# A change to a kernel

A Trainium2 kernel in Tile for eight cores. Each change is traced through the code before it is run; then its result is given, and at the end why.

## The inputs

From the reference program:

~~~python
D_MODEL = 2048
BATCH = 1
SEQ = 256
DEPTH = 1
RET_HEADS = 8
RET_DK = 128
RET_DV = 256
RET_CHUNK = 128
POOL_WINDOWS = (2, 4, 8, 16)
POOL_GROUPS = len(POOL_WINDOWS)
POOL_DIM = 1024
POOL_GDIM = POOL_DIM // POOL_GROUPS
N_BRANCH = 2
PEER_HEADS = 8
PEER_NKEYS = 128
PEER_N_EXPERTS = PEER_NKEYS * PEER_NKEYS
PEER_DKEY = 256
PEER_DHALF = PEER_DKEY // 2
PEER_TOPK = 16
PEER_BLOCK = 128
ROPE_BASE = 10000.0
EPS = 1e-6
Q_DIM = RET_HEADS * RET_DK
V_DIM = RET_HEADS * RET_DV
SPLITS = (Q_DIM, Q_DIM, V_DIM, V_DIM, POOL_DIM, N_BRANCH * D_MODEL)
IN_COLS = sum(SPLITS)
kernel_name = "hybrid_retention_pool_peer_block"
_drawn_inputs = setup_float32
def setup_float32(seed: int = 0) -> dict:
    key = jax.random.key(0)
    ks = jax.random.split(key, 16)
    f32 = jnp.float32
    nrm = lambda k, shape, scale: jax.random.normal(k, shape, f32) * scale
    return {
        "x": nrm(ks[0], (BATCH, SEQ, D_MODEL), 1.0),
        "norm1_w": 1.0 + nrm(ks[1], (DEPTH, D_MODEL), 0.02),
        "w_in": nrm(ks[2], (DEPTH, D_MODEL, IN_COLS), D_MODEL ** -0.5),
        "w_ret_o": nrm(ks[3], (DEPTH, V_DIM, D_MODEL), V_DIM ** -0.5),
        "w_pool_lin": nrm(ks[4], (DEPTH, POOL_GROUPS, POOL_GDIM, POOL_GDIM), POOL_GDIM ** -0.5),
        "pool_scale": 1.0 + nrm(ks[5], (DEPTH, POOL_DIM), 0.1),
        "w_pool_o": nrm(ks[6], (DEPTH, POOL_DIM, D_MODEL), POOL_DIM ** -0.5),
        "w_out": nrm(ks[7], (DEPTH, D_MODEL, D_MODEL), D_MODEL ** -0.5),
        "norm2_w": 1.0 + nrm(ks[8], (DEPTH, D_MODEL), 0.02),
        "peer_w_q": nrm(ks[9], (DEPTH, D_MODEL, PEER_HEADS * PEER_DKEY), D_MODEL ** -0.5),
        "peer_sub_keys": nrm(ks[10], (DEPTH, 2, PEER_NKEYS, PEER_DHALF), PEER_DHALF ** -0.5),
        "peer_u": nrm(ks[11], (DEPTH, PEER_N_EXPERTS, D_MODEL), D_MODEL ** -0.5),
        "peer_v": nrm(ks[12], (DEPTH, PEER_N_EXPERTS, D_MODEL), 0.5),
        "final_norm_w": 1.0 + nrm(ks[13], (D_MODEL,), 0.02),
    }
def setup_float32(seed=0):
    import zlib
    import numpy as np
    out = dict(_drawn_inputs(seed))
    spreads = {}
    factors = {}
    for name, (base, spread) in spreads.items():
        noise = np.random.default_rng([zlib.crc32(name.encode()), seed]).standard_normal(out[name].shape)
        drawn = base * np.exp(spread * noise) if base else spread * noise
        out[name] = __import__('jax').numpy.asarray(drawn.astype(out[name].dtype))
    for name, factor in factors.items():
        out[name] = (out[name] * factor).astype(out[name].dtype)
    return out
def setup_inputs():
    return {k: jnp.asarray(v).astype(jnp.bfloat16) for k, v in setup_float32(0).items()}
~~~

## The kernel

This version passes the check below. Lines that stand in the diff are not repeated here, as marked.

~~~python
import numpy as np
import ml_dtypes
from concourse import mybir
import concourse.bass as bass
bf = mybir.dt.bfloat16
f32 = mybir.dt.float32
u32 = mybir.dt.uint32
ACTF = mybir.ActivationFunctionType
OP = mybir.AluOpType
AX = mybir.AxisListType
R8 = ("core_a", "core_b", "hbm")
EPS = 1e-6
NS4 = 19
def input_shard_spec():
    return {
        "w_ret_o": (None, None, R8),
        "w_pool_lin": (None, ("core_a", "core_b"), None, "hbm"),
        "pool_scale": (None, R8),
        "w_pool_o": (None, None, R8),
        "w_out": (None, None, R8),
        "norm2_w": (None, R8),
        "peer_w_q": (None, None, R8),
        "peer_u": (None, R8, None),
        "peer_v": (None, R8, None),
        "final_norm_w": (R8,),
    }
def _tables():
    b16 = ml_dtypes.bfloat16
    p = np.arange(128)
    half = 64
    inv = (10000.0 ** (-np.arange(half, dtype=np.float32) / half)).astype(np.float32)
    cosT = np.zeros((128, 2, 64), np.float32)
    sinT = np.zeros((128, 2, 64), np.float32)
    for tt in range(2):
        ang = (p + 128 * tt).astype(np.float32)[:, None] * inv[None]
        cosT[:, tt] = np.cos(ang)
        sinT[:, tt] = np.sin(ang)
    ident = np.eye(128, dtype=np.float32)
    sf = np.concatenate([cosT.reshape(128, -1), sinT.reshape(128, -1), ident], 1)
    iota128 = np.tile(np.arange(128, dtype=np.float32), (128, 1))
    iota16 = np.tile(np.arange(16, dtype=np.float32), (128, 1))
    sb = np.concatenate([ident, iota128, iota16, np.ones((128, 128), np.float32)], 1).astype(b16)
    cf = np.zeros((8, 128, 384 + 256), np.float32)
    cb = np.zeros((8, 128, 384 + 64), np.float32)
    t = np.arange(256)
    for c in range(8):
        lg = np.log(1.0 - 2.0 ** (-5.0 - c))
        d0 = t[None, :] - p[:, None]
        m0 = np.where(d0 >= 0, np.exp(lg * np.maximum(d0, 0)), 0.0)
        cf[c, :, 0:256] = m0 * 128.0 ** -0.5
        cf[c, :, 256:384] = m0[:, 0:128] * 128.0 ** -0.5
        w = 2 ** (c // 2 + 1)
        cnt = np.minimum(t + 1, w)
        cf[c, :, 384:640] = (1.0 / cnt)[None]
        band = np.zeros((256, 256))
        for tq in range(256):
            lo = max(0, tq - w + 1)
            band[lo:tq + 1, tq] = 1.0
            band[tq, tq] -= cnt[tq]
        cb[c, :, 0:256] = band[0:128]
        cb[c, :, 256:384] = band[128:256, 128:256]
        for j in range(32):
            tok = 32 * c + j
            cb[c, tok % 128, 384 + (tok // 128) * 32 + j] = 1.0
    return sf.astype(np.float32), sb, cf.astype(np.float32), cb.astype(b16)
def kernel(tc, ins, outs):
    nc = tc.nc
    SP, ACT, V, PL, PE = nc.sync, nc.scalar, nc.vector, nc.gpsimd, nc.tensor
    G8 = [list(range(8))]
    sfT, sbT, cfT, cbT = _tables()
    d_sf = nc.inline_tensor(sfT, name="c_sf")
    d_sb = nc.inline_tensor(sbT, name="c_sb")
    d_cf = nc.inline_tensor(cfT, name="c_cf")
    d_cb = nc.inline_tensor(cbT, name="c_cb")
    pid = SP.partition_id()
    pida = ACT.partition_id()
    x, w_in = ins["x"], ins["w_in"]
    with tc.sbuf_pool(name="sb", bufs=1) as sb, tc.psum_pool(name="ps", bufs=1) as ps:
        def T(shape, dt, name, tag=None, bufs=None):
            kw = {}
            if bufs is not None:
                kw["bufs"] = bufs
            return sb.tile(shape, dt, name=name, tag=tag or name, **kw)
        def PB(name):
            return ps.tile([128, 512], f32, name=name, tag="big", bufs=5)
        def PTR(name):
            return ps.tile([128, 1024], bf, name=name, tag="tr", bufs=3)
        xn = T([128, 2, 2048], bf, "xn", "s8", 4)
        xv = x[0].rearrange("(a p) d -> p a d", p=128)
        SP.dma_start(out=xn[:, :, 0:1024], in_=xv[:, :, 0:1024])
        SP.dma_start(out=xn[:, :, 1024:2048], in_=xv[:, :, 1024:2048])
        sbc = T([128, 400], bf, "sbc")
        ACT.dma_start(out=sbc[:], in_=d_sb.ap()[:, 0:400])
# ... lines 94 to 114 stand in the diff
        cbc = T([128, 448], bf, "cbc")
        ACT.dma_start(out=cbc[:], in_=d_cb.ap()[bass.ds(pida, 1)].rearrange("o p f -> p (o f)"))
# ... lines 117 to 124 stand in the diff
        xo = T([128, 2, 256], bf, "xo")
# ... lines 126 to 133 stand in the diff
        def ldw8(name, key):
# ... lines 135 to 160 stand in the diff
        onesb = sbc[:, 272:400]
# ... lines 162 to 167 stand in the diff
        PL.memset(mhalf[:], -0.5)
        econ = T([128, 32], f32, "econ")
        PL.memset(econ[:], float(np.e))
        poolr = T([128, 8, 256], bf, "poolr")
        retr = T([128, 8, 512], bf, "retr")
        mixr = T([128, 8, 512], bf, "mixr")
# ... lines 174 to 186 stand in the diff
            def send(dst, src, sem, **kw):
                return cc.remote_dma_broadcast_einops(dst, src, remote_sem=sem, **kw)
            pt = PTR("pt_v")
            PE.transpose(pt[:, 0:32], vst[:], identb[0:32, 0:32])
# ... lines 191 to 196 stand in the diff
                ptv = pt[:].rearrange("p (k t) -> p k t", k=4)
                for k in range(4):
                    for tt in range(2):
                        kk = kb * 4 + k
                        PE.transpose(ptv[:, k, tt * 128:(tt + 1) * 128], xn[:, tt, kk * 128:(kk + 1) * 128], identb)
                if kb % 2 == 0:
                    V.tensor_tensor(xT[:, kb * 4:kb * 4 + 4, :], ptv, w1T[:, kb * 4:kb * 4 + 4].unsqueeze(2).to_broadcast([128, 4, 256]), OP.mult)
                else:
# ... lines 205 to 219 stand in the diff
                    V.tensor_scalar(dg[:, tt * 128:(tt + 1) * 128], identf, r[:, tt:tt + 1], None, OP.mult)
                pb = PB(name + "p")
                PE.matmul(pb[:, 0:256], lhsT=onesf[:], rhs=dg[:], start=True, stop=True)
                o = T([128, 256], f32, name)
                ACT.copy(o[:], pb[:, 0:256])
                return o
            pA = [PB(f"pA{tt}") for tt in range(2)]
            for k in range(16):
                for tt in range(2):
                    PE.matmul(pA[tt][:], lhsT=xT[:, k, tt * 128:(tt + 1) * 128], rhs=wA[k // 4][:, k % 4, :], start=(k == 0), stop=(k == 15))
            RB1 = row_bcast(rs1, "RB1")
            qk = []
            vn = []
            for tt in range(2):
                qkt = T([128, 4, 64], f32, f"qk{tt}", "f1", 8)
                ACT.activation(qkt[:], pA[tt][:, 0:256].rearrange("p (a f) -> p a f", a=4), ACTF.Copy, scale=rs1[:, tt:tt + 1])
                vt = T([128, 256], bf, f"vn{tt}")
                ACT.activation(vt[:], pA[tt][:, 256:512], ACTF.Copy, scale=rs1[:, tt:tt + 1])
                qk.append(qkt)
                vn.append(vt)
            qkT = T([128, 2, 256], bf, "qkT", "f1", 8)
            pt = PTR("pt_qk")
            for tt in range(2):
                a_ = T([128, 4, 64], f32, f"ra{tt}", "f1", 8)
                b_ = T([128, 4, 64], f32, f"rb{tt}", "f1", 8)
                o_ = T([128, 2, 2, 64], bf, f"ro{tt}", "f1", 8)
                V.tensor_tensor(a_[:], qk[tt][:], cosT[:, tt:tt + 1, :].to_broadcast([128, 4, 64]), OP.mult)
                PL.tensor_tensor(b_[:], qk[tt][:], sinT[:, tt:tt + 1, :].to_broadcast([128, 4, 64]), OP.mult)
                av = a_[:].rearrange("p (q h) f -> p q h f", q=2)
                bv = b_[:].rearrange("p (q h) f -> p q h f", q=2)
                V.tensor_tensor(o_[:, :, 0, :], av[:, :, 0, :], bv[:, :, 1, :], OP.subtract)
                V.tensor_tensor(o_[:, :, 1, :], bv[:, :, 0, :], av[:, :, 1, :], OP.add)
                for q in range(2):
                    PE.transpose(pt[:, q * 256 + tt * 128:q * 256 + tt * 128 + 128], o_[:, q].rearrange("p h f -> p (h f)"), identb)
            V.tensor_copy(qkT[:], pt[:, 0:512].rearrange("p (q t) -> p q t", q=2))
            pS = PB("pS")
            PE.matmul(pS[:, 0:256], lhsT=qkT[:, 1, 0:128], rhs=qkT[:, 0, :], start=True, stop=True)
            PE.matmul(pS[:, 256:384], lhsT=qkT[:, 1, 128:256], rhs=qkT[:, 0, 128:256], start=True, stop=True)
            sT = T([128, 384], bf, "sT", "f1", 8)
            V.tensor_tensor(sT[:], pS[:, 0:384], cfc[:, 0:384], OP.mult)
            pR = PB("pR")
            PE.matmul(pR[:, 0:256], lhsT=sT[:, 0:128], rhs=vn[0][:], start=True, stop=True)
            PE.matmul(pR[:, 256:512], lhsT=sT[:, 128:256], rhs=vn[0][:], start=True, stop=False)
            PE.matmul(pR[:, 256:512], lhsT=sT[:, 256:384], rhs=vn[1][:], start=False, stop=True)
            pB_ = [PB(f"pB{tt}") for tt in range(2)]
            for k in range(16):
                for tt in range(2):
                    PE.matmul(pB_[tt][:], lhsT=xT[:, k, tt * 128:(tt + 1) * 128], rhs=wB[k // 4][:, k % 4, :], start=(k == 0), stop=(k == 15))
            bst = T([128, 2, 6], f32, "bst")
            mv = T([128, 2, 2], f32, "mv")
            gn = T([128, 2, 256], f32, "gn", "f2", 5)
            for tt in range(2):
                V.bn_stats(bst[:, tt, :], pR[:, tt * 256:(tt + 1) * 256])
                V.bn_aggr(mv[:, tt, :], bst[:, tt, :])
            grs = T([128, 2], f32, "grs")
            PL.tensor_scalar(grs[:], mv[:, :, 1], EPS, None, OP.add)
            PL.tensor_tensor(grs[:], grs[:], mhalf[:], OP.pow)
            for tt in range(2):
                V.tensor_scalar(gn[:, tt, :], pR[:, tt * 256:(tt + 1) * 256], mv[:, tt, 0:1], grs[:, tt:tt + 1], OP.subtract, OP.mult)
            pinn = T([128, 2, 256], bf, "pinn", "f1", 8)
            sg = T([128, 2, 256], f32, "sg", "f2", 5)
# ... lines 281 to 290 stand in the diff
                PE.matmul(pP[:, j * 256 + 128:j * 256 + 256], lhsT=pinn[:, 1, j * 128:(j + 1) * 128], rhs=cbc[:, 256:384], start=False, stop=True)
            pooled = T([128, 2, 256], bf, "pooled", "f1", 8)
            V.tensor_tensor(pooled[:], pP[:].rearrange("p (j t) -> p j t", j=2), cfc[:, 384:640].unsqueeze(1).to_broadcast([128, 2, 256]), OP.mult)
            pL = PB("pL")
# ... lines 295 to 301 stand in the diff
            for j in range(2):
                for tt in range(2):
                    PE.transpose(pt[:, j * 256 + tt * 128:j * 256 + tt * 128 + 128], retn[:, tt, j * 128:(j + 1) * 128], identb)
            V.tensor_copy(retT[:], pt[:, 0:512])
# ... lines 306 to 312 stand in the diff
                for j in range(2):
# ... lines 314 to 325 stand in the diff
            ACT.copy(xoT[:], pt[:, 0:512].rearrange("p (j t) -> p j t", j=2))
            ACT.copy(skT[:], pt[:, 512:768].rearrange("p (j t) -> p j t", j=2))
            pYP = PB("pYP")
            for j in range(2):
# ... lines 330 to 360 stand in the diff
            zT = T([128, 2, 256], bf, "zT", "f1", 8)
            sq = T([128, 2, 256], bf, "sq", "f1", 8)
# ... lines 363 to 373 stand in the diff
                    PE.matmul(pQ1[:, tt:tt + 1], lhsT=sq[:, j, tt * 128:(tt + 1) * 128], rhs=onesb[:, 0:1], start=(j == 0), stop=(j == 1))
            ssp = T([128, 2], f32, "ssp")
            V.tensor_copy(ssp[:], pQ1[:, 0:2])
            n3 += send(z2r[:], ssp[:], S[3], repeat=AG)
            cc.wait_inc(S[3], n3, acquire=[zr[:], z2r[:]])
            ss2 = T([128, 2], f32, "ss2")
            V.tensor_reduce(ss2[:], z2r[:].rearrange("p r t -> p t r"), AX.X, OP.add)
            rs2 = rstd_of(ss2[:], "rs2")
            x1n = T([128, 2, 256], f32, "x1n")
            pt1 = PB("pt1")
# ... lines 384 to 396 stand in the diff
            for tt in range(2):
                for a in range(2):
                    o = (tt * 2 + a) * 128
                    PE.matmul(psc[:, o:o + 128], lhsT=qT[:, a, tt * 128:(tt + 1) * 128], rhs=skT[:, a, :], start=True, stop=True)
            s_sb = T([128, 2, 2, 128], f32, "s_sb", "f2", 5)
            for tt in range(2):
                ACT.activation(s_sb[:, tt], psc[:, tt * 256:(tt + 1) * 256].rearrange("p (a k) -> p a k", a=2), ACTF.Copy, scale=rs2[:, tt:tt + 1])
            gA = T([128, 16, 256], bf, "gA", "s8", 4)
            def ustep(i2):
                pa = PB(f"pU{i2}")
# ... lines 407 to 413 stand in the diff
            vals = T([128, 2, 2, 16], f32, "vals")
            idx = T([128, 2, 2, 16], u32, "idx")
            msg = T([128, 2, 3, 16], bf, "msg")
            best = T([128, 2, 16], f32, "best")
            pos = T([128, 2, 16], u32, "pos")
            NEG = -3.0e38
            for tt in range(2):
                for a in range(2):
                    s2 = T([128, 128], f32, f"s2_{tt}{a}", "s2", 2)
                    V.max(vals[:, tt, a, 0:8], s_sb[:, tt, a, :])
                    V.max_index(idx[:, tt, a, 0:8], vals[:, tt, a, 0:8], s_sb[:, tt, a, :])
                    V.match_replace(s2[:], vals[:, tt, a, 0:8], s_sb[:, tt, a, :], NEG)
                    V.max(vals[:, tt, a, 8:16], s2[:])
                    V.max_index(idx[:, tt, a, 8:16], vals[:, tt, a, 8:16], s2[:])
                cand = T([128, 16, 16], f32, f"cand{tt}", "cand", 1)
                cand2 = T([128, 256], f32, f"cand2{tt}", "cand2", 1)
                V.tensor_tensor(cand[:], vals[:, tt, 0, :].unsqueeze(2).to_broadcast([128, 16, 16]), vals[:, tt, 1, :].unsqueeze(1).to_broadcast([128, 16, 16]), OP.add)
                cf_ = cand[:].rearrange("p a b -> p (a b)")
                V.max(best[:, tt, 0:8], cf_)
                V.max_index(pos[:, tt, 0:8], best[:, tt, 0:8], cf_)
                V.match_replace(cand2[:], best[:, tt, 0:8], cf_, NEG)
                V.max(best[:, tt, 8:16], cand2[:])
                V.max_index(pos[:, tt, 8:16], best[:, tt, 8:16], cand2[:])
            idxb = T([128, 2, 2, 16], bf, "idxb")
            V.tensor_copy(idxb[:], idx[:])
            pab = T([128, 2, 2, 16], u32, "pab")
            V.tensor_scalar(pab[:, :, 0, :], pos[:], 4, None, OP.logical_shift_right)
            V.tensor_scalar(pab[:, :, 1, :], pos[:], 15, None, OP.bitwise_and)
            pabb = T([128, 2, 2, 16], bf, "pabb")
            V.tensor_copy(pabb[:], pab[:])
            eq = T([128, 4, 16, 16], bf, "eq", "f2", 5)
            V.tensor_tensor(eq[:], pabb[:].rearrange("p t a k -> p (t a) k").unsqueeze(3).to_broadcast([128, 4, 16, 16]), iota16.unsqueeze(1).unsqueeze(1).to_broadcast([128, 4, 16, 16]), OP.is_equal)
            V.tensor_tensor(eq[:], eq[:], idxb[:].rearrange("p t a k -> p (t a) k").unsqueeze(2).to_broadcast([128, 4, 16, 16]), OP.mult)
            with nc.allow_low_precision("indices below 128 are exact in bf16"):
                V.tensor_reduce(msg[:, :, 0:2, :], eq[:].rearrange("p (t a) k c -> p t a k c", t=2), AX.X, OP.add)
            eg = T([128, 2, 16], f32, "eg")
            es = T([128, 2], f32, "es")
            V.tensor_tensor(eg[:], best[:], best[:, :, 0:1].to_broadcast([128, 2, 16]), OP.subtract)
            PL.tensor_tensor(eg[:], econ[:].rearrange("p (t k) -> p t k", t=2), eg[:], OP.pow)
            V.tensor_reduce(es[:], eg[:], AX.X, OP.add)
            er = T([128, 2], f32, "er")
            V.reciprocal(er[:], es[:])
            V.tensor_tensor(msg[:, :, 2, :], eg[:], er[:].unsqueeze(2).to_broadcast([128, 2, 16]), OP.mult)
            n4 = send(msgr[:], msg[:].rearrange("p t c k -> p (t c k)"), S[4], repeat=AG)
            cc.wait_inc(S[4], n4, acquire=[msgr[:]])
            for i in range(4, 8):
                utrans(i)
            for i2 in range(3):
                ustep(i2)
            for i in range(8, 12):
                utrans(i)
            psel = PB("psel")
            mvr = T([128, 6, 8, 16], bf, "mvr")
            V.tensor_copy(mvr[:], msgr[:].rearrange("p r (g k) -> p g r k", g=6))
            for c in range(3):
                for tt in range(2):
                    PE.matmul(psel[:, c * 32:(c + 1) * 32], lhsT=mvr[:, tt * 3 + c].rearrange("p r k -> p (r k)"), rhs=cbc[:, 384 + tt * 32:384 + tt * 32 + 32], start=(tt == 0), stop=(tt == 1))
            sel = T([128, 3, 32, 2], bf, "sel")
            V.tensor_copy(sel[:], psel[:, 0:96].rearrange("p (c t) -> p c t", c=3).unsqueeze(3).to_broadcast([128, 3, 32, 2]))
            OI = T([128, 32, 128], bf, "OI", "s8", 4)
            OJ = T([128, 32, 128], bf, "OJ", "s8", 4)
            def pairb(c, lo, n):
                return sel[:, c, lo:lo + n, :].unsqueeze(2).to_broadcast([128, n, 64, 2])
            def v4(t, lo, n):
                return t[:, lo:lo + n, :].rearrange("p t (a b) -> p t a b", b=2)
            iop = iota128.rearrange("p (a b) -> p a b", b=2).unsqueeze(1)
            gs = T([128, 8, 512], bf, "gs", "s8", 4)
            gsv = gs[:].rearrange("p s (i t) -> p (s i) t", i=16)
            for lo in range(0, 32, 8):
                n = 8
                V.tensor_tensor(v4(OI, lo, n), iop.to_broadcast([128, n, 64, 2]), pairb(0, lo, n), OP.is_equal)
                V.tensor_tensor(v4(OI, lo, n), v4(OI, lo, n), pairb(2, lo, n), OP.mult)
                V.tensor_tensor(v4(OJ, lo, n), iop.to_broadcast([128, n, 64, 2]), pairb(1, lo, n), OP.is_equal)
                for tb in range(lo, lo + n, 4):
                    pg = PB(f"pg{tb}")
                    for t in range(4):
                        PE.matmul(pg[:, t * 128:(t + 1) * 128], lhsT=OJ[:, tb + t, :], rhs=OI[:, tb + t, :], start=True, stop=True)
                    ACT.copy(gsv[:, :, tb:tb + 4].rearrange("p i t -> p t i"), pg[:].rearrange("p (t i) -> p t i", t=4))
            n5 = send(retr[:], gs[:], S[5], rearrange=A2A)
            cc.wait_inc(S[5], n5, acquire=[retr[:]])
            for i2 in range(3, 6):
# ... lines 495 to 500 stand in the diff
            Grv = retr[:].rearrange("p r (i t) -> p i r t", i=16)
            for ib in range(0, 16, 2):
                for i in range(ib, ib + 2):
                    V.tensor_tensor(W[:, i].rearrange("p (r t) -> p r t", r=8), gA[:, i].rearrange("p (r t) -> p r t", r=8), Grv[:, i], OP.mult)
# ... lines 505 to 566 stand in the diff
~~~

## The check

Each version is built for the chip and then run in the instruction-level simulator with its race detector on. The run must end, and the outputs must be finite and agree with the reference within bounds. A version can fail by a data race, a semaphore race, a deadlock, NaN or inf, wrong values, a read of memory that it has not written, or a refusal by the build. The simulator fills memory that was never written with NaN and refuses most reads of bytes that still belong to an earlier tile. Tile gives a tile its slot at its first write; tiles of one tag take their slots in the order in which the code first writes them, while other ready work may be reordered; a deadlock over slots is found when the kernel is built.

## Change 1, to the kernel above

~~~diff
--- before.py
+++ after.py
@@ -94,21 +94,30 @@
         vst = T([32, 128], bf, "vst")
         V.memset(vst[:], 0.0)
         ACT.dma_start(out=vst[0:16, :], in_=ins["norm1_w"][0].rearrange("(k p) -> k p", p=128))
-        ACT.dma_start(out=vst[16:18, :], in_=ins["norm2_w"][0].rearrange("(k p) -> k p", p=128))
-        ACT.dma_start(out=vst[18:19, :], in_=ins["pool_scale"][0].rearrange("(k p) -> k p", p=128))
+        n2b = T([128, 2], bf, "n2b")
+        ACT.dma_start(out=n2b[:], in_=ins["norm2_w"][0].rearrange("(p j) -> p j", j=2))
+        ACT.dma_start(out=vst[16:17, :], in_=ins["pool_scale"][0].rearrange("(k p) -> k p", p=128))
         sfc = T([128, 384], f32, "sfc")
         ACT.dma_start(out=sfc[:], in_=d_sf.ap())
+        chain = []
+        def bulk(insts, depth):
+            names = [i.ins.name for i in insts]
+            if len(chain) >= depth:
+                for b in insts:
+                    for n in chain[-depth]:
+                        tc.add_manual_dep(b.ins, n, mybir.DependencyInfo(mybir.DependencyClass.Sync, mybir.DependencyReason.DATA), reason="load depth")
+            chain.append(names)
         def W4(name):
             return T([128, 4, 512], bf, name, "s4", NS4)
         def ldw(dst, off, width, kq, nk):
             src = w_in[0, kq * 128:(kq + nk) * 128, bass.ds(off, width)]
-            SP.dma_start(out=dst, in_=src.rearrange("(k p) c -> p k c", p=128))
+            return SP.dma_start(out=dst, in_=src.rearrange("(k p) c -> p k c", p=128))
         wA, wB, wC = [], [], []
         for kq in range(0, 16, 4):
             t = W4(f"wA{kq}")
-            ldw(t[:, :, 0:128], pid * 128, 128, kq, 4)
-            ldw(t[:, :, 128:256], pid * 128 + 1024, 128, kq, 4)
-            ldw(t[:, :, 256:512], pid * 256 + 2048, 256, kq, 4)
+            bulk([ldw(t[:, :, 0:128], pid * 128, 128, kq, 4),
+                  ldw(t[:, :, 128:256], pid * 128 + 1024, 128, kq, 4),
+                  ldw(t[:, :, 256:512], pid * 256 + 2048, 256, kq, 4)], 4)
             wA.append(t)
         cfc = T([128, 640], f32, "cfc")
         ACT.dma_start(out=cfc[:], in_=d_cf.ap()[bass.ds(pida, 1)].rearrange("o p f -> p (o f)"))
@@ -117,8 +126,8 @@
         pgrp = pid // 2
         for kq in range(0, 16, 4):
             t = W4(f"wB{kq}")
-            ldw(t[:, :, 0:256], pid * 256 + 4096, 256, kq, 4)
-            ldw(t[:, :, 256:512], pgrp * 256 + 6144, 256, kq, 4)
+            bulk([ldw(t[:, :, 0:256], pid * 256 + 4096, 256, kq, 4),
+                  ldw(t[:, :, 256:512], pgrp * 256 + 6144, 256, kq, 4)], 4)
             wB.append(t)
         wlin = T([128, 2, 128], bf, "wlin")
         SP.dma_start(out=wlin[:], in_=ins["w_pool_lin"][0, 0].rearrange("(k p) c -> p k c", p=128))
@@ -126,8 +135,8 @@
         SP.dma_start(out=xo[:], in_=x[0, :, bass.ds(pid * 256, 256)].rearrange("(a p) d -> p a d", p=128))
         for kq in range(0, 16, 4):
             t = W4(f"wC{kq}")
-            ldw(t[:, :, 0:256], pid * 256 + 7168, 256, kq, 4)
-            ldw(t[:, :, 256:512], pid * 256 + 9216, 256, kq, 4)
+            bulk([ldw(t[:, :, 0:256], pid * 256 + 7168, 256, kq, 4),
+                  ldw(t[:, :, 256:512], pid * 256 + 9216, 256, kq, 4)], 3)
             wC.append(t)
         skn = T([128, 2, 128], bf, "skn")
         SP.dma_start(out=skn[:], in_=ins["peer_sub_keys"][0].rearrange("a k d -> k a d"))
@@ -135,26 +144,27 @@
             r = []
             for h in range(2):
                 t = T([128, 8, 256], bf, f"{name}{h}", "s4", NS4)
-                SP.dma_start(out=t[:], in_=ins[key][0, h * 1024:(h + 1) * 1024].rearrange("(k p) c -> p k c", p=128))
+                bulk([SP.dma_start(out=t[:], in_=ins[key][0, h * 1024:(h + 1) * 1024].rearrange("(k p) c -> p k c", p=128))], 3)
                 r.append(t)
             return r
         wpo = T([128, 8, 256], bf, "wpo", "s4", NS4)
-        SP.dma_start(out=wpo[:], in_=ins["w_pool_o"][0].rearrange("(k p) c -> p k c", p=128))
+        bulk([SP.dma_start(out=wpo[:], in_=ins["w_pool_o"][0].rearrange("(k p) c -> p k c", p=128))], 3)
         wro = ldw8("wro", "w_ret_o")
         wou = ldw8("wou", "w_out")
-        wqq = ldw8("wqq", "peer_w_q")
+        wqq = []
+        wqv = ins["peer_w_q"][0].rearrange("(r g i j) c -> r i g (j c)", r=8, g=8, j=2)
+        for h in range(2):
+            t = T([128, 4, 512], bf, f"wqq{h}", "s4", NS4)
+            bulk([SP.dma_start(out=t[16 * r:16 * r + 16], in_=wqv[r, :, h * 4:h * 4 + 4, :]) for r in range(8)], 3)
+            wqq.append(t)
         wf = T([128, 256], bf, "wf")
         SP.dma_start(out=wf[:], in_=ins["final_norm_w"][:].unsqueeze(0).to_broadcast([128, 256]))
         ur = []
         for i in range(16):
-            t = T([128, 2048], bf, f"ur{i}", "s4", NS4)
-            SP.dma_start(out=t[:], in_=ins["peer_u"][0, i * 128:(i + 1) * 128, :])
+            t = T([128, 4, 512], bf, f"ur{i}", "raw", 3)
+            uv_ = ins["peer_u"][0, i * 128:(i + 1) * 128, :].rearrange("(m j) (a d) -> a j m d", m=4, a=4)
+            bulk([SP.dma_start(out=t[32 * a:32 * a + 32], in_=uv_[a]) for a in range(4)], 3)
             ur.append(t)
-        vv = []
-        for i in range(16):
-            t = T([128, 2048], bf, f"vv{i}", "s4", NS4)
-            SP.dma_start(out=t[:], in_=ins["peer_v"][0, i * 128:(i + 1) * 128, :])
-            vv.append(t)
         identb = sbc[:, 0:128]
         iota128 = sbc[:, 128:256]
         iota16 = sbc[:, 256:272]
@@ -162,6 +172,9 @@
         cosT = sfc[:, 0:128].rearrange("p (a f) -> p a f", a=2)
         sinT = sfc[:, 128:256].rearrange("p (a f) -> p a f", a=2)
         identf = sfc[:, 256:384]
+        warm = T([1, 2], f32, "warm")
+        PL.memset(warm[:], 0.0)
+        ACT.activation(warm[:, 1:2], warm[:, 0:1], ACTF.Gelu)
         onesf = T([128, 128], f32, "onesf")
         PL.memset(onesf[:], 1.0)
         mhalf = T([128, 2], f32, "mhalf")
@@ -174,13 +187,13 @@
         zr = T([128, 8, 512], bf, "zr")
         z2r = T([128, 8, 2], f32, "z2r")
         msgr = T([128, 8, 96], bf, "msgr")
-        yr2 = T([128, 2, 8, 128], bf, "yr2")
-        yr = [poolr[:].rearrange("p r f -> p (r f)").rearrange("p (q r f) -> p q r f", q=2, r=8)[:, q] for q in range(2)]
-        yr += [yr2[:, q] for q in range(2)]
-        xr = mixr[:].rearrange("p r f -> p (r f)").rearrange("p (q r f) -> p q r f", q=4, r=8)
-        sr = T([128, 8, 2], f32, "sr")
+        yr2 = T([128, 4, 8, 64], bf, "yr2")
+        xr = mixr[:].rearrange("p r f -> p (r f)")
+        xr0 = xr[:, 0:2048].rearrange("p (r f) -> p r f", r=8)
+        xr1 = xr[:, 2048:4096].rearrange("p (q r f) -> p q r f", q=4, r=8)
+        sr = T([128, 2, 8], f32, "sr")
         outsh = [poolr[:], retr[:], mixr[:], zr[:], z2r[:], msgr[:], yr2[:], sr[:]]
-        with tc.collective(replica_groups=G8, shared_outs=outsh, sems=8) as cc:
+        with tc.collective(replica_groups=G8, shared_outs=outsh, sems=16) as cc:
             S = cc.sems
             AG = "R p f -> S p R f"
             A2A = "R p S f -> S p R f"
@@ -191,6 +204,8 @@
             vT = T([128, 32], f32, "vT")
             V.tensor_copy(vT[:], pt[:, 0:32])
             w1T = vT[:, 0:16]
+            n2T = T([128, 2], f32, "n2T")
+            V.tensor_copy(n2T[:], n2b[:])
             xT = T([128, 16, 256], bf, "xT", "s8", 4)
             for kb in range(4):
                 pt = PTR(f"pt_x{kb}")
@@ -205,15 +220,17 @@
                     for k in range(4):
                         ACT.activation(xT[:, kb * 4 + k, :], ptv[:, k, :], ACTF.Copy, scale=w1T[:, kb * 4 + k:kb * 4 + k + 1])
             ss1 = T([128, 2], f32, "ss1")
-            junk = T([128, 2048], bf, "junk", "uT", 4)
+            junk = T([128, 2048], bf, "junk", "s8", 4)
             for tt in range(2):
                 ACT.activation(junk[:], xn[:, tt, :], ACTF.Square, accum_out=ss1[:, tt:tt + 1])
             def rstd_of(ss, name):
                 r = T([128, ss.shape[1]], f32, name)
                 PL.tensor_scalar(r[:], ss, 1.0 / 2048, EPS, OP.mult, OP.add)
-                PL.tensor_tensor(r[:], r[:], mhalf[:], OP.pow)
+                PL.tensor_tensor(r[:], r[:], mhalf[:, 0:ss.shape[1]], OP.pow)
                 return r
             rs1 = rstd_of(ss1[:], "rs1")
+            hs1 = T([128, 2], f32, "hs1")
+            PL.tensor_scalar(hs1[:], rs1[:], 0.5, None, OP.mult)
             def row_bcast(r, name):
                 dg = T([128, 256], f32, name + "d", "rbd", 1)
                 for tt in range(2):
@@ -281,10 +298,10 @@
             gr = T([128, 2, 256], f32, "gr", "f2", 5)
             for tt in range(2):
                 ACT.activation(pinn[:, tt, :], pB_[tt][:, 256:512], ACTF.Copy, scale=rs1[:, tt:tt + 1])
-                ACT.activation(sg[:, tt, :], pB_[tt][:, 0:256], ACTF.Sigmoid, scale=rs1[:, tt:tt + 1])
-                V.scalar_tensor_tensor(gr[:, tt, :], pB_[tt][:, 0:256], rs1[:, tt:tt + 1], gn[:, tt, :], OP.mult, OP.mult)
+                ACT.activation(sg[:, tt, :], pB_[tt][:, 0:256], ACTF.Tanh, scale=hs1[:, tt:tt + 1])
+                V.scalar_tensor_tensor(gr[:, tt, :], pB_[tt][:, 0:256], hs1[:, tt:tt + 1], gn[:, tt, :], OP.mult, OP.mult)
             retn = T([128, 2, 256], bf, "retn", "f1", 8)
-            V.tensor_tensor(retn[:], gr[:], sg[:], OP.mult)
+            V.scalar_tensor_tensor(retn[:], sg[:], 1.0, gr[:], OP.add, OP.mult)
             pP = PB("pP")
             for j in range(2):
                 PE.matmul(pP[:, j * 256:j * 256 + 256], lhsT=pinn[:, 0, j * 128:(j + 1) * 128], rhs=cbc[:, 0:256], start=True, stop=False)
@@ -295,7 +312,7 @@
             for j in range(2):
                 PE.matmul(pL[:, 0:256], lhsT=wlin[:, j, :], rhs=pooled[:, j, :], start=(j == 0), stop=(j == 1))
             pls = T([128, 256], bf, "pls", "f1", 8)
-            ACT.activation(pls[:], pL[:, 0:256], ACTF.Copy, scale=vT[:, 18:19])
+            ACT.activation(pls[:], pL[:, 0:256], ACTF.Copy, scale=vT[:, 16:17])
             n0 = send(poolr[:], pls[:], S[0], repeat=AG)
             retT = T([128, 512], bf, "retT", "f1", 8)
             pt = PTR("pt_ret")
@@ -306,7 +323,7 @@
             n1 = send(retr[:], retT[:], S[1], repeat=AG)
             cc.wait_inc(S[0], n0, acquire=[poolr[:]])
             cc.wait_inc(S[1], n1, acquire=[retr[:]])
-            gts = T([128, 4, 256], f32, "gts", "uT", 4)
+            gts = T([128, 4, 256], f32, "gts", "s8", 4)
             gsig = gts
             for half in range(2):
                 pC = PB(f"pC{half}")
@@ -314,12 +331,12 @@
                     for k in range(16):
                         PE.matmul(pC[:, j * 256:(j + 1) * 256], lhsT=wC[k // 4][:, k % 4, half * 256 + j * 128:half * 256 + j * 128 + 128], rhs=xT[:, k, :], start=(k == 0), stop=(k == 15))
                 V.tensor_tensor(gts[:, half * 2:half * 2 + 2, :], pC[:].rearrange("p (j t) -> p j t", j=2), RB1[:].unsqueeze(1).to_broadcast([128, 2, 256]), OP.mult)
-                ACT.activation(gsig[:, half * 2:half * 2 + 2, :], gts[:, half * 2:half * 2 + 2, :], ACTF.Sigmoid)
+                ACT.activation(gsig[:, half * 2:half * 2 + 2, :], gts[:, half * 2:half * 2 + 2, :], ACTF.Tanh, scale=0.5)
             xoT = T([128, 2, 256], bf, "xoT")
             pt = PTR("pt_xo")
             for j in range(2):
                 for tt in range(2):
-                    PE.transpose(pt[:, j * 256 + tt * 128:j * 256 + tt * 128 + 128], xo[:, tt, j * 128:(j + 1) * 128], identb)
+                    PE.transpose(pt[:, j * 256 + tt * 128:j * 256 + tt * 128 + 128], xo[:, tt, :].rearrange("p (c s) -> p s c", s=2)[:, j, :], identb)
             skT = T([128, 2, 128], f32, "skT")
             for a in range(2):
                 PE.transpose(pt[:, 512 + a * 128:640 + a * 128], skn[:, a, :], identb)
@@ -330,31 +347,24 @@
                 for k in range(8):
                     PE.matmul(pYP[:, j * 256:(j + 1) * 256], lhsT=wpo[:, k, j * 128:(j + 1) * 128], rhs=poolr[:, k, :], start=(k == 0), stop=(k == 7))
             mp = T([128, 2, 256], f32, "mp", "f2", 5)
-            V.tensor_tensor(mp[:], pYP[:].rearrange("p (j t) -> p j t", j=2), gsig[:, 2:4, :], OP.mult)
+            V.scalar_tensor_tensor(mp[:], gsig[:, 2:4, :], 1.0, pYP[:].rearrange("p (j t) -> p j t", j=2), OP.add, OP.mult)
             mixT = T([128, 512], bf, "mixT", "f1", 8)
             m1 = T([128, 2, 256], f32, "m1", "f2", 5)
             pYR = [PB(f"pYR{j}") for j in range(2)]
             for j in range(2):
                 for k in range(16):
                     PE.matmul(pYR[j][:, 0:256], lhsT=wro[k // 8][:, k % 8, j * 128:(j + 1) * 128], rhs=retr[:, k // 2, (k % 2) * 256:(k % 2) * 256 + 256], start=(k == 0), stop=(k == 15))
-                V.tensor_tensor(m1[:, j, :], pYR[j][:, 0:256], gsig[:, j, :], OP.mult)
+                V.scalar_tensor_tensor(m1[:, j, :], gsig[:, j, :], 1.0, pYR[j][:, 0:256], OP.add, OP.mult)
                 V.tensor_tensor(mixT[:, j * 256:(j + 1) * 256], m1[:, j, :], mp[:, j, :], OP.add)
             n2 = send(mixr[:], mixT[:], S[2], repeat=AG)
             cc.wait_inc(S[2], n2, acquire=[mixr[:]])
             uT = [None] * 16
             def utrans(i):
-                t = T([128, 16, 128], bf, f"uT{i}", "uT", 4)
-                for hh in range(2):
-                    pt = PTR(f"pt_u{i}_{hh}")
-                    for k in range(8):
-                        kk = hh * 8 + k
-                        PE.transpose(pt[:, k * 128:(k + 1) * 128], ur[i][:, kk * 128:(kk + 1) * 128], identb)
-                    dst = t[:, hh * 8:hh * 8 + 8, :].rearrange("p k e -> p (k e)")
-                    if hh == 0:
-                        V.tensor_copy(dst, pt[:])
-                    else:
-                        ACT.copy(dst, pt[:])
-                uT[i] = t
+                t = T([128, 8, 4, 32], f32, f"uT{i}", "s4", NS4)
+                src = ur[i][:].bitcast(f32).rearrange("p m (h f i) -> p m f h i", h=2, f=8)
+                for m in range(4):
+                    V.transpose(t[:, :, m, :], src[:, m])
+                uT[i] = t[:].rearrange("p f m j -> p (f m j)").bitcast(bf).rearrange("p (f e s) -> p f s e", f=8, s=2)
             for i in range(4):
                 utrans(i)
             x1T = T([128, 2, 256], f32, "x1T")
@@ -363,11 +373,11 @@
             for j in range(2):
                 pX = PB(f"pX{j}")
                 for k in range(16):
-                    PE.matmul(pX[:, 0:256], lhsT=wou[k // 8][:, k % 8, j * 128:(j + 1) * 128], rhs=mixr[:, k // 2, (k % 2) * 256:(k % 2) * 256 + 256], start=(k == 0), stop=(k == 15))
-                V.tensor_tensor(x1T[:, j, :], pX[:, 0:256], xoT[:, j, :], OP.add)
-                V.tensor_scalar(zT[:, j, :], x1T[:, j, :], vT[:, 16 + j:17 + j], None, OP.mult)
+                    PE.matmul(pX[:, 0:256], lhsT=wou[k // 8][:, k % 8, :].rearrange("p (c s) -> p s c", s=2)[:, j, :], rhs=mixr[:, k // 2, (k % 2) * 256:(k % 2) * 256 + 256], start=(k == 0), stop=(k == 15))
+                V.scalar_tensor_tensor(x1T[:, j, :], pX[:, 0:256], 0.5, xoT[:, j, :], OP.mult, OP.add)
+                V.tensor_scalar(zT[:, j, :], x1T[:, j, :], n2T[:, j:j + 1], None, OP.mult)
                 ACT.activation(sq[:, j, :], x1T[:, j, :], ACTF.Square)
-            n3 = send(zr[:], zT[:].rearrange("p j t -> p (j t)"), S[3], repeat=AG)
+            n3 = send(zr[:].rearrange("p r f -> p (r f)"), zT[:].rearrange("p j t -> p (j t)"), S[3], repeat="R (g i) f -> S (R i) (g f)", sizes={"g": 8})
             pQ1 = PB("pSS")
             for tt in range(2):
                 for j in range(2):
@@ -384,13 +394,13 @@
             for tt in range(2):
                 for j in range(2):
                     PE.transpose(pt1[:, tt * 256 + j * 128:tt * 256 + j * 128 + 128], x1T[:, j, tt * 128:(tt + 1) * 128], identf)
-            ACT.copy(x1n[:], pt1[:].rearrange("p (a d) -> p a d", a=2))
+            ACT.copy(x1n[:].rearrange("p a (c s) -> p a s c", s=2), pt1[:].rearrange("p (a s c) -> p a s c", a=2, s=2))
             zk = lambda k: zr[:, k // 2, (k % 2) * 256:(k % 2) * 256 + 256]
             qT = T([128, 2, 256], f32, "qT", "f2", 5)
             for a in range(2):
                 pq = PB(f"pq{a}")
                 for k in range(16):
-                    PE.matmul(pq[:, 0:256], lhsT=wqq[k // 8][:, k % 8, a * 128:(a + 1) * 128], rhs=zk(k), start=(k == 0), stop=(k == 15))
+                    PE.matmul(pq[:, 0:256], lhsT=wqq[k // 8][:, (k // 2) % 4, (k % 2) * 256 + a * 128:(k % 2) * 256 + a * 128 + 128], rhs=zk(k), start=(k == 0), stop=(k == 15))
                 ACT.copy(qT[:, a, :], pq[:, 0:256])
             RB2 = row_bcast(rs2, "RB2")
             psc = PB("psc")
@@ -407,7 +417,7 @@
                 for h in range(2):
                     i = i2 * 2 + h
                     for k in range(16):
-                        PE.matmul(pa[:, h * 256:(h + 1) * 256], lhsT=uT[i][:, k, :], rhs=zk(k), start=(k == 0), stop=(k == 15))
+                        PE.matmul(pa[:, h * 256:(h + 1) * 256], lhsT=uT[i][:, k // 2, k % 2, :], rhs=zk(k), start=(k == 0), stop=(k == 15))
                 a1 = T([128, 2, 256], f32, f"a1_{i2}", "f2", 5)
                 V.tensor_tensor(a1[:], pa[:].rearrange("p (h t) -> p h t", h=2), RB2[:].unsqueeze(1).to_broadcast([128, 2, 256]), OP.mult)
                 ACT.activation(gA[:, i2 * 2:i2 * 2 + 2, :], a1[:], ACTF.Gelu)
@@ -495,6 +505,11 @@
                 ustep(i2)
             for i in range(12, 16):
                 utrans(i)
+            vv = []
+            for i in range(16):
+                t = T([128, 2048], bf, f"vv{i}", "s4", NS4)
+                bulk([SP.dma_start(out=t[:], in_=ins["peer_v"][0, i * 128:(i + 1) * 128, :])], 3)
+                vv.append(t)
             for i2 in range(6, 8):
                 ustep(i2)
             W = T([128, 16, 256], bf, "W", "s8", 4)
@@ -505,62 +520,71 @@
             def vmm(pY, tt, q, i):
                 rv = vv[i][:].rearrange("p (r q c) -> p r q c", r=8, q=4)[:, :, q, :]
                 PE.matmul(pY[:].rearrange("p (r c) -> p r c", r=8), lhsT=W[:, i, tt * 128:(tt + 1) * 128], rhs=rv, start=(i == 0), stop=(i == 15))
-            ysall = T([128, 4, 8, 2, 64], bf, "ysall", "s8", 4)
-            ys = [ysall[:, q] for q in range(4)]
-            ny = 0
-            def evac(pY, tt, q):
-                src = pY[:].rearrange("p (r c) -> p r c", r=8)
+            ys0 = T([128, 8, 256], bf, "ys0", "s4", NS4)
+            ys1 = T([128, 4, 8, 64], bf, "ys1", "s4", NS4)
+            x2 = T([128, 2, 256], f32, "x2")
+            xw = T([128, 2, 256], bf, "xw")
+            ssq = T([128, 2, 4], f32, "ssq")
+            sso = T([128, 2], f32, "sso")
+            ot = T([128, 2, 2048], bf, "ot", "s8", 4)
+            ov = outs[0][0].rearrange("(a p) d -> p a d", p=128)
+            def reduce_part(src, tt, lo, n, slot):
+                ysum = T([128, 256], f32, f"ysum{tt}{lo}", "ysum", 2)
+                V.tensor_reduce(ysum[:, 0:n], src, AX.X, OP.add)
+                V.tensor_tensor(x2[:, tt, lo:lo + n], ysum[:, 0:n], x1n[:, tt, lo:lo + n], OP.add)
+                V.tensor_tensor(xw[:, tt, lo:lo + n], x2[:, tt, lo:lo + n], wf[:, lo:lo + n], OP.mult)
+                j = T([128, 256], bf, f"sqj{tt}{lo}", "sqj", 2)
+                ACT.activation(j[:, 0:n], x2[:, tt, lo:lo + n], ACTF.Square, accum_out=ssq[:, tt, slot:slot + 1])
+            def final(tt):
+                ss3 = T([128, 1], f32, f"ss3{tt}")
+                V.tensor_reduce(ss3[:], sr[:, tt, :], AX.X, OP.add)
+                rs3 = rstd_of(ss3[:], f"rs3{tt}")
                 if tt == 0:
-                    V.tensor_copy(ys[q][:, :, tt, :], src)
+                    V.tensor_scalar(ot[:, 0, :], xr[:, 0:2048], rs3[:, 0:1], None, OP.mult)
+                    SP.dma_start(out=ov[:, 0, :], in_=ot[:, 0, :])
                 else:
-                    ACT.copy(ys[q][:, :, tt, :], src)
-            x2 = T([128, 4, 2, 64], f32, "x2")
-            xw = T([128, 4, 2, 64], bf, "xw")
-            sqj = T([128, 2, 64], bf, "sqj", "sqj", 2)
-            ssq = T([128, 2, 4], f32, "ssq")
-            def ysend(q, sem):
-                return send(yr[q], ys[q].rearrange("p s t c -> p s (t c)"), sem, rearrange=A2A)
-            def yred(q):
-                ysum = T([128, 128], f32, f"ysum{q}", "ysum", 2)
-                V.tensor_reduce(ysum[:], yr[q].rearrange("p r f -> p f r"), AX.X, OP.add)
-                V.tensor_tensor(x2[:, q], ysum[:].rearrange("p (t c) -> p t c", t=2), x1n[:, :, q * 64:(q + 1) * 64], OP.add)
-                for tt in range(2):
-                    j = T([128, 64], bf, f"sqj{q}{tt}", "sqj", 2)
-                    ACT.activation(j[:], x2[:, q, tt, :], ACTF.Square, accum_out=ssq[:, tt, q:q + 1])
-                V.tensor_tensor(xw[:, q], x2[:, q], wf[:, q * 64:(q + 1) * 64].unsqueeze(1).to_broadcast([128, 2, 64]), OP.mult)
-                return send(xr[:, q], xw[:, q].rearrange("p t c -> p (t c)"), S[7], repeat=AG)
+                    for h in range(2):
+                        dst = ot[:, 1, :].rearrange("p (r q c) -> p q r c", r=8, q=4)[:, :, h * 4:h * 4 + 4, :]
+                        if h == 0:
+                            V.tensor_scalar(dst, xr1[:, :, h * 4:h * 4 + 4, :], rs3[:, 0:1], None, OP.mult)
+                        else:
+                            for q in range(4):
+                                ACT.activation(dst[:, q], xr1[:, q, h * 4:h * 4 + 4, :], ACTF.Copy, scale=rs3[:, 0:1])
+                        SP.dma_start(out=ov[:, 1, h * 1024:(h + 1) * 1024], in_=ot[:, 1, h * 1024:(h + 1) * 1024])
             p4 = [PB(f"pY{n}") for n in range(4)]
             for i in range(16):
-                for q in range(2):
-                    for tt in range(2):
-                        vmm(p4[q * 2 + tt], tt, q, i)
-            nA = 0
-            for q in range(2):
-                for tt in range(2):
-                    evac(p4[q * 2 + tt], tt, q)
-                nA += ysend(q, S[6])
-            for q in range(2, 4):
-                for tt in range(2):
-                    pY = PB(f"pY{q}{tt}")
-                    for i in range(16):
-                        vmm(pY, tt, q, i)
-                    evac(pY, tt, q)
-                nA += ysend(q, S[6])
-            cc.wait_inc(S[6], nA, acquire=[poolr[:], yr2[:]])
-            nx = 0
+                for q in range(4):
+                    vmm(p4[q], 0, q, i)
             for q in range(4):
-                nx += yred(q)
-            sso = T([128, 2], f32, "sso")
-            V.tensor_reduce(sso[:], ssq[:], AX.X, OP.add)
-            nx += send(sr[:], sso[:], S[7], repeat=AG)
-            cc.wait_inc(S[7], nx, acquire=[mixr[:], sr[:]])
-        ss3 = T([128, 2], f32, "ss3")
-        V.tensor_reduce(ss3[:], sr[:].rearrange("p r t -> p t r"), AX.X, OP.add)
-        rs3 = rstd_of(ss3[:], "rs3")
-        ot = T([128, 2, 2048], bf, "ot", "s8", 4)
-        ov = outs[0][0].rearrange("(a p) d -> p a d", p=128)
-        xrv = xr.rearrange("p q r (t c) -> p t r q c", t=2)
-        for tt in range(2):
-            dst = ot[:, tt, :].rearrange("p (r q c) -> p r q c", r=8, q=4)
-            V.tensor_scalar(dst, xrv[:, tt], rs3[:, tt:tt + 1], None, OP.mult)
-            SP.dma_start(out=ov[:, tt, :], in_=ot[:, tt, :])
+                (V.tensor_copy if q % 2 else ACT.copy)(ys0[:, :, q * 64:(q + 1) * 64], p4[q][:].rearrange("p (r c) -> p r c", r=8))
+            n6 = send(poolr[:], ys0[:], S[6], rearrange=A2A)
+            cc.wait_inc(S[6], n6, acquire=[poolr[:]])
+            def vq(q):
+                pY = PB(f"pY1{q}")
+                for i in range(16):
+                    vmm(pY, 1, q, i)
+                pv = pY[:].rearrange("p (r c) -> p r c", r=8)
+                ACT.copy(ys1[:, q, 0:4], pv[:, 0:4])
+                V.tensor_copy(ys1[:, q, 4:8], pv[:, 4:8])
+                n = send(yr2[:, q], ys1[:, q], S[8 + q], rearrange=A2A)
+                cc.wait_inc(S[8 + q], n, acquire=[yr2[:, q]])
+            def r1(q):
+                reduce_part(yr2[:, q].rearrange("p r f -> p f r"), 1, q * 64, 64, q)
+                return send(xr1[:, q], xw[:, 1, q * 64:(q + 1) * 64], S[7], repeat=AG)
+            vq(0)
+            reduce_part(poolr[:].rearrange("p r f -> p f r"), 0, 0, 256, 0)
+            n12 = send(xr0, xw[:, 0, :], S[12], repeat=AG)
+            n12 += send(sr[:, 0, :].unsqueeze(2), ssq[:, 0, 0:1], S[12], repeat=AG)
+            cc.wait_inc(S[12], n12, acquire=[xr0, sr[:, 0, :]])
+            vq(1)
+            nx = r1(0)
+            final(0)
+            vq(2)
+            nx += r1(1)
+            vq(3)
+            nx += r1(2)
+            nx += r1(3)
+            V.tensor_reduce(sso[:, 1:2], ssq[:, 1, :], AX.X, OP.add)
+            nx += send(sr[:, 1, :].unsqueeze(2), sso[:, 1:2], S[7], repeat=AG)
+            cc.wait_inc(S[7], nx, acquire=[xr[:, 2048:4096], sr[:, 1, :]])
+            final(1)
~~~

### Trace

**Step 1. The diff in order.**
- `vst` loses two rows, `pool_scale` moves to row 16, and `n2b` is new.
- `bulk` adds Sync edges between loads. `wqq` gets a new layout. `ur` moves to tag "raw" (3 slots). The `vv` loads move behind `utrans(15)`.
- `warm`, `n2T` and `hs1` are new. `yr2`, `xr0`, `xr1` and `sr` are recut, and `sems` becomes 16.
- `junk` and `gts` move from "uT" to "s8". Sigmoid becomes Tanh with halves folded in.
- `utrans` becomes a 32x32 `V.transpose` of fp32 pairs into "s4". `zr`, `x1T`, `xoT` and `x1n` get interleaved channels.
- The tail is split by `tt`, with semaphores 6, 7, 8 to 11 and 12.

**Step 2. Small vectors.** The `pool_scale` shard is 1024/8 = 128 values, so it fills one row, `vst[16:17]`. The memset covers all 32 rows, and the reader is now `vT[:, 16:17]`. `n2b` holds channel 2p+j, and `n2T` is copied whole before `n2T[:, j:j+1]` is read. `warm` is memset before the activation reads it. These agree.

**Step 3. Do the gates keep their value?** sigmoid(x) = 0.5(1 + tanh(x/2)). `sg` is tanh(hs1·pB) and `gr` is pB·hs1·gn, where hs1 = rs1/2. Then `retn` = (sg+1)·gr carries the half. In the mix, `(gsig+1)*pYP` and `(gsig+1)*pYR` are each doubled, and `pX*0.5 + xoT` halves their sum once. Each `scalar_tensor_tensor` has at most one PSUM tensor, which the Trainium skill's PSUM page requires of a VectorE instruction.

**Step 4. Which channel sits on which partition?**
- `wou` columns `(c s) -> s c`, index j, give x1T[p, j] = local channel 2p+j. `xo` uses the same view and `n2b` agrees.
- The send pattern `"R (g i) f -> S (R i) (g f)"` with g=8 has i=16. Receiver partition 16R+i, free g·512+j·256+t, holds d = 256R+32g+2i+j.
- `zk(k)` reads g=k//2, j=k%2.
- `wqq` rows `(r g i j)` give the same d on partition 16r+i. The tile index is k//8 = g//4, the middle index (k//2)%4, the column (k%2)·256+a·128. At k=0 this is (0, 0, 0); at k=9, tile 1, index 0, offset 256; at k=15, tile 1, index 3, offset 256. They match, and eight 16-row loads fill all 128 partitions.

The source side regroups partitions, and the DMA page warns against partition steps in later dims. How the send helper splits this is not printed, so that part stays open.

**Step 5. `utrans`.** `uv_` puts u[m·32+j, a·512+d'] at partition 32a+j. As fp32 a row has 256 pairs, split h=2, f=8, i=16. For one m, each f block is 32 wide over (h, i). Transposing in 32x32 blocks gives t[32a+16h+i, f, m, j] = pair h·128+f·16+i of quarter a, so d = 512a+256h+32f+2i+s. With R = 2a+h this is 256R+32f+2i+s, the `zr` order.

The bf16 view `(f e s) -> f s e` has e = 32m+j, the expert row, so psum partitions stay natural. All m from 0 to 3 are written, so nothing is unwritten. Does fp32 damage the pairs? The high half is a finite bf16 weight, so no pair is a NaN pattern. The skill gives the 32x32 block limit but does not state the rule for 4-byte elements; that remains a risk.

**Step 6. Slots of "s4" and "raw".** First writes: wA, wB, wC 12, wpo 1, wro 2, wou 2, wqq 2 = 19 = `NS4`. Then uT0 to uT15 reuse wA, wB, wC, wpo, wro0, wro1 and wou0, all read by matmuls placed earlier than the corresponding `utrans`. vv0 to vv2 take wou1 and wqq. vv3 takes uT0, freed by `ustep(0)`. vv15 takes uT12, freed by `ustep(6)`, which needs no `vv`. ys0 and ys1 take uT13 and uT14. All tiles are 4096 bytes.

In "raw", ur3 waits for `utrans(0)`, which needs ur0 and the wA0 slot. ur15 waits for `utrans(12)`. The `vv` loads come last of the loads on SP, so nothing needed by `utrans` sits behind them. No cycle.

**Step 7. `bulk` edges.** ur0 gets an edge to wou1, ur1 to the eight wqq0 loads, ur3 to ur0. Each name is an earlier load, so if `from_inst` is the waiter the edges point backwards in code and agree with slot order. The opposite meaning would close a cycle; the edge is placed on the later instruction by name, which fits the waiter reading.

**Step 8. "s8" and space.** Order: xn, xT, junk, gts, gA, OI, OJ, gs, W, ot. gA takes a slot after xn or junk ends, and OI, OJ, gs take those of junk, xT, gts, all dead by then. W and ot follow OI and OJ. "uT" frees 16384 bytes and "raw" takes 12288; `ysum` and `sqj` add under 2 KiB, so space does not grow.

**Step 9. Remote overwrites.** `poolr` is rewritten by `ys0`, sent after W. W needs `retr` from every core, which needs every core's msg, which lies behind its `pYP`. `mixr` is rewritten by `xr0`, sent after S[6] has every core's ys0; each core's `pX` came before its zr, hence before that. `yr2`, `sr` and the two halves of `mixr` are each written once by the tail.

**Step 10. Semaphores.** S[6] carries one send, S[8] to S[11] one each, S[12] two sends with one wait on the total, and S[7] five sends (four r1, one sr) with one wait on the total. Every wait follows its core's own send, so cores cannot wait in a ring. The highest index is 12 of 16.

**Step 11. Tail values.** ys0[r, 64q+c] is d = 256r+64q+c, and `x1n` was written through `(c s) -> s c`, so its channels are natural. xr0 is (r, 256), already natural; xr1[q, r, c] goes through the `(r q c)` view of `ot`, halves h covering r from 0 to 3 and 4 to 7. Slots 0 to 3 of ssq[:, 1] are written before the sum; only slot 0 of ssq[:, 0] is read. `mhalf[:, 0:1]` fits the one-column `ss3`. p4 holds four "big" banks, and pY10 takes the fifth.

**Step 12. Weighing.** No fault is found. The riskiest new access is the matmul of `uT[i][:, k // 2, k % 2, :]` against `zk(k)`, closed by the index equality d = 256R+32f+2i+s from `src = ur[i][:].bitcast(f32).rearrange("p m (h f i) -> p m f h i", h=2, f=8)`. The open points are the partition-splitting send and the fp32 transpose operands. The forecast is a pass.

Verdict before the run: it passes the check (chance of passing: 79 in 100).

### Result

The version passed the check.

## Why change 1 passed

A near version deadlocked:

~~~text
concourse.bass_interp.DeadlockException: Deadlock detected!
Tile ur7_232 (needed by I-233, InstDMACopy from kernel.py::166) is waiting for a slot of tag 's4' of pool 'sb' (bufs=22); all of that tag's slots are held by ur0_197, ur1_202, ur2_207, ur3_212, ur4_217, ur5_222, ur6_227, wB0_137, wB12_146, wB4_140, wB8_143, wC0_153, wC12_162, wC4_156, wC8_159, wou0_173, wou1_175, wpo_167, wqq0_177, wqq1_186, wro0_169, wro1_171.
If the tiles on a line above must be live at the same time, raise bufs= for their tag or give some of them another tag.
Core 0, ins I-238, InstDMACopy from kernel.py::166 deadlocked waiting for instruction I-233, InstDMACopy from kernel.py::166 to start in instruction I-238
[cut]
~~~

From that version to this one:

~~~diff
--- before.py
+++ after.py
@@ -11,5 +11,5 @@
 R8 = ("core_a", "core_b", "hbm")
 EPS = 1e-6
-NS4 = 22
+NS4 = 19
 def input_shard_spec():
     return {
@@ -162,13 +162,8 @@
         ur = []
         for i in range(16):
-            t = T([128, 4, 512], bf, f"ur{i}", "s4", NS4)
+            t = T([128, 4, 512], bf, f"ur{i}", "raw", 3)
             uv_ = ins["peer_u"][0, i * 128:(i + 1) * 128, :].rearrange("(m j) (a d) -> a j m d", m=4, a=4)
             bulk([SP.dma_start(out=t[32 * a:32 * a + 32], in_=uv_[a]) for a in range(4)], 3)
             ur.append(t)
-        vv = []
-        for i in range(16):
-            t = T([128, 2048], bf, f"vv{i}", "s4", NS4)
-            bulk([SP.dma_start(out=t[:], in_=ins["peer_v"][0, i * 128:(i + 1) * 128, :])], 3)
-            vv.append(t)
         identb = sbc[:, 0:128]
         iota128 = sbc[:, 128:256]
@@ -226,5 +221,5 @@
                         ACT.activation(xT[:, kb * 4 + k, :], ptv[:, k, :], ACTF.Copy, scale=w1T[:, kb * 4 + k:kb * 4 + k + 1])
             ss1 = T([128, 2], f32, "ss1")
-            junk = T([128, 2048], bf, "junk", "s4", NS4)
+            junk = T([128, 2048], bf, "junk", "s8", 4)
             for tt in range(2):
                 ACT.activation(junk[:], xn[:, tt, :], ACTF.Square, accum_out=ss1[:, tt:tt + 1])
@@ -329,5 +324,5 @@
             cc.wait_inc(S[0], n0, acquire=[poolr[:]])
             cc.wait_inc(S[1], n1, acquire=[retr[:]])
-            gts = T([128, 4, 256], f32, "gts", "s4", NS4)
+            gts = T([128, 4, 256], f32, "gts", "s8", 4)
             gsig = gts
             for half in range(2):
@@ -511,4 +506,9 @@
             for i in range(12, 16):
                 utrans(i)
+            vv = []
+            for i in range(16):
+                t = T([128, 2048], bf, f"vv{i}", "s4", NS4)
+                bulk([SP.dma_start(out=t[:], in_=ins["peer_v"][0, i * 128:(i + 1) * 128, :])], 3)
+                vv.append(t)
             for i2 in range(6, 8):
                 ustep(i2)
~~~

The easiest break is tag order over slots. Tile first writes the tiles of one tag in code order, so a working tile queued behind loads must wait for them all; this rule is part of the check, and the message fits it.

In the near version, "s4" also carried `ur`, `vv`, `junk` and `gts`. Its 22 slots held ur0 to ur6 (7) and 15 weights; the four wA slots had been recycled. The next slots to come free were those of wB. wB is read only by the `pB_` matmuls, whose tiles come sixth and seventh on the five "big" banks, behind `pA`, `RB1p`, `pS` and `pR`. `pA` leaves its banks through `scale=rs1[:, tt:tt + 1]`, and `rs1` needs `junk`, which stood behind ur7 to vv15. So ur7 waited for work that waited for `junk`; the other weights in the message are read by still later matmuls, and the message fits, since the wA slots had been reused and no wB slot had. A second cycle lay behind it (not run): uT0, after vv15 in the same tag, could never free a `ur`.

The passing version puts `junk` and `gts` in "s8", where xn, xT, junk and gts take the four slots at once. `ur` has "raw", whose slots `utrans` frees. The `vv` loads follow `utrans(15)`, so "s4" runs 19 weights, uT, vv, ys, each reused slot freed by work that needs neither the tile that takes it nor any later one in the tag.

On a chip. No chip run of this version is shown, and a pass in the simulator leaves that open.

The trace in hindsight. The forecast was right, and no step that bears on it is false. Step 1 is wrong on one item: `x1n` keeps natural channels, as step 11 says; only the copy into it is interleaved. Step 6 decided it: its 19 weights, uT on the first 16 freed slots and vv3 on uT0 all recount. Its gap is that it never followed how wB is released: through `pA`, `rs1` and `junk`. Step 8 lists `junk` third in "s8", which supplies the missing half without saying so. Step 4 rested on the unprinted inside of `cc.remote_dma_broadcast_einops`, which `send` calls, step 7 on a guess at the edge's direction, and step 5 left the 4-byte transpose open. The pass settles all three for the builder and simulator only.

To carry over. When prefetch loads share a slot tag with working tiles, list the tag's first writes in code order and check that the release of each reused slot needs neither the tile that takes it nor any later one in that list, following PSUM banks and scales as well as direct readers.
